# A change to a kernel

A Trainium2 kernel in raw Bass. Each change is traced through the code before it is run; then its result is given, and at the end why.

## The inputs

From the reference program:

~~~python
D_MODEL = 1024
BATCH = 1
SEQ = 256
DEPTH = 2
N_A_LAYERS = DEPTH // 2
N_B_LAYERS = DEPTH - N_A_LAYERS
MLSTM_HEADS = 4
MLSTM_INNER = 2 * D_MODEL
MLSTM_HEAD_DIM = MLSTM_INNER // MLSTM_HEADS
CONV_WIDTH = 4
MLSTM_CHUNK = 128
ATTN_HEADS = 16
ATTN_HEAD_DIM = D_MODEL // ATTN_HEADS
MOBA_BLOCK = 256
MOBA_TOPK = 3
MOBA_QCHUNK = 32
N_EXPERTS = 16
N_GROUPS = 4
EXPERTS_PER_GROUP = N_EXPERTS // N_GROUPS
MOE_TOPK = 2
D_FF_EXPERT = 512
MOE_ROW_BLOCK = 256
DEEPNORM_ALPHA = (2.0 * DEPTH) ** 0.25
DEEPNORM_BETA = (8.0 * DEPTH) ** -0.25
LN_EPS = 1e-5
N_MOD_PER_LAYER = 6
D_FF = 2816
FFN_RESID = 0.5
EPS = 1e-6
GM_WIDTH = 512
GM_GROUPS = 4
GM_GROUP_DIM = GM_WIDTH // GM_GROUPS
GM_CHUNK = 128
MLA_HEADS = 8
MLA_Q_RANK = 384
MLA_KV_RANK = 256
MLA_NOPE = 64
MLA_ROPE = 32
MLA_QK_DIM = MLA_NOPE + MLA_ROPE
MLA_V = 64
MLA_WIDTH = MLA_HEADS * MLA_V
ROPE_THETA = 10000.0
Q_BLOCK = 128
SSD_HEADS = 8
SSD_HEAD_DIM = 64
SSD_INNER = SSD_HEADS * SSD_HEAD_DIM
SSD_GROUPS = 2
def setup_inputs(seed=0):
    out = dict(first_inputs(seed))
    for name, value in second_inputs(seed + 1).items():
        if name != "x":
            out[name + "_2"] = value
    return out
def setup_inputs(seed=0):
    import zlib
    import numpy as np
    out = dict(_drawn_inputs(seed))
    spreads = {}
    factors = {'a_gn_g': 8.0,
     'a_skip': 8.0,
     'gm_v_norm_2': 7.39,
     'mla_q_norm_2': 8.0,
     'mla_kv_norm_2': 5.56,
     'mla_q_gain_2': 8.0,
     'mla_k_gain_2': 8.0,
     'ssd_conv_b_2': 3.019}
    for name, (base, spread) in spreads.items():
        noise = np.random.default_rng([zlib.crc32(name.encode()), seed]).standard_normal(out[name].shape)
        drawn = base * np.exp(spread * noise) if base else spread * noise
        out[name] = __import__('jax').numpy.asarray(drawn.astype(out[name].dtype))
    for name, factor in factors.items():
        out[name] = (out[name] * factor).astype(out[name].dtype)
    return out
~~~

## The kernel

This version passes the check below. Parts that the changes do not touch are left out, as marked.

~~~python
from contextlib import ExitStack
import numpy as np
import concourse.bass as bass
from concourse import mybir
F32 = mybir.dt.float32
F32R = mybir.dt.float32r
I32 = mybir.dt.int32
ALU = mybir.AluOpType
ACT = mybir.ActivationFunctionType
AX = mybir.AxisListType
P = 128
T = 256
TT = T // P
D = 1024
DC = D // P
DEPTH = 2
# ... lines 17 to 25 left out
CONV = 4
PAD = CONV - 1
# ... lines 28 to 34 left out
GMW = 512
GMG = 4
QR = 384
KVR = 256
MH = 8
NOPE = 64
ROPE = 32
HR = ROPE // 2
QK = NOPE + ROPE
MV = 64
SH = 8
SHD = 64
SI = SH * SHD
SG = 2
XBC = SI + 2 * SG * P
O_U, O_V, O_CQ, O_CKV, O_KR = 0, GMW, 2 * GMW, 2 * GMW + QR, 2 * GMW + QR + KVR
O_Z = O_KR + ROPE
O_XBC = O_Z + SI
# ... lines 53 to 84 left out
        self.sem, self.seen = sem, {}
    def upto(self, who, n=1):
        self.seen[who] = self.seen.get(who, 0) + n
        return self.seen[who]
def build(nc, A, out):
    ctx = ExitStack()
    with ctx:
# ... lines 92 to 97 left out
        H = sb("H", [P, DC, T])
# ... lines 99 to 102 left out
        SQ = sb("SQ", [P, DC, T])
        pcol = sb("pcol", [P, 4, P])
        ident = sb("ident", [P, P])
        ones = sb("ones", [P, P])
        upper = sb("upper", [P, TT, T])
        neg_st = sb("neg_st", [P, TT, T])
        neg_qk = sb("neg_qk", [P, TT, T])
# ... lines 110 to 113 left out
        gmw = sb("gmw", [P, DEPTH, GMG, P])
        bsb = sb("bsb", [P, DEPTH, GMG, P])
# ... lines 116 to 130 left out
        eps_rms = sb("eps_rms", [P, 1])
        one_c = sb("one_c", [P, 1])
        nrm = sb("nrm", [P, 2, T])
        sm = sb("sm", [P, 540])
# ... lines 135 to 155 left out
        def view(off, *shape, parts=P):
            n = int(np.prod(shape))
            v = arena[0:parts, off:off + n]
            if len(shape) == 2:
                return v.rearrange("p (a b) -> p a b", a=shape[0])
            if len(shape) == 3:
                return v.rearrange("p (a b c) -> p a b c", a=shape[0], b=shape[1])
            return v
        col = {}
        for t, rows in enumerate(TABLE):
# ... lines 166 to 169 left out
        def vec(name, i):
            t, r = col[name]
            return pcol[:, t, r + i:r + i + 1]
# ... lines 173 to 191 left out
        h_ready = Signal(sem("h_ready"))
# ... lines 193 to 199 left out
        pad_cleared = Signal(sem("pad_cleared"))
# ... lines 201 to 237 left out
        vsq_ready = Signal(sem("vsq_ready"))
        vn_ready = Signal(sem("vn_ready"))
        sp_ready = Signal(sem("sp_ready"))
        qksq_ready = Signal(sem("qksq_ready"))
# ... lines 242 to 244 left out
        lat_ready = Signal(sem("lat_ready"))
# ... lines 246 to 259 left out
        def bank_of(name):
            return bank[uses[name] % 4]
        def full(name):
            k = uses[name]
            return bank_full[k % 4], k // 4 + 1
        def drained(name):
            k = uses[name]
            return bank_drained[k % 4], k // 4 + 1
# ... lines 268 to 346 left out
        yA, yB, yC = (view(1024 * i, 4, T) for i in range(3))
        zs = view(3072, 4, T)
        xb = view(4096, 8, PAD + T)
        xv = view(6168, 8, T)
        us = view(8216, 4, T)
        vn = view(9240, TT, GMW)
        cq = view(10264, 3, T)
        ckv = view(11032, 2, T)
        krs = view(11544, TT, ROPE)
        wT = view(11608, GMG, P)
# ... lines 357 to 359 left out
        Kt = view(O2 + 1536, TT, MH, QK)
        qksq = view(O2 + 3072, 1536)
# ... lines 362 to 373 left out
        def _(pe):
            mm = nc.tensor.matmul
            def fill(name):
                k = len(uses)
                uses[name] = k
                if k >= 4:
                    pe.wait_ge(bank_drained[k % 4], k // 4)
                return bank[k % 4]
            def filled(name, ins):
                ins.then_inc(bank_full[uses[name] % 4], 1)
# ... lines 384 to 390 left out
            def used_by(name):
                freed[-1] = full(name)
            def product(name, w, rhs, fresh=None, part=P):
                b = fill(name)
                n = w.shape[1]
                for k in range(n):
                    if fresh is not None:
                        pe.wait_ge(fresh.sem, fresh.upto("pe"))
                    last = mm(b[0:part, 0:T], w[:, k, :], rhs[:, k, :], start=(k == 0), stop=(k == n - 1))
                filled(name, last)
# ... lines 401 to 417 left out
            def column_sums(name, src, n, fresh=None, moved=None):
                b = fill(name)
                for k in range(n):
                    if fresh is not None:
                        pe.wait_ge(fresh.sem, fresh.upto("pe"))
                    if moved is not None:
                        pe.wait_ge(*drained(f"{moved}{k}"))
                    last = mm(b[:, 0:T], ones[:, :], src[:, k, :], start=(k == 0), stop=(k == n - 1))
                filled(name, last)
# ... lines 427 to 636 left out
            def moe(l):
# ... lines 638 to 648 left out
                def unit(i, odd, n, k, cols):
                    u = u0 + PAIR_UNITS * odd + n
                    pe.wait_ge(w_landed[u % WSLOTS], i * (48 * 2 * PAIR_UNITS // WSLOTS) + 48 * (u // WSLOTS + 1))
                    return wring[:, u % WSLOTS, 0:k * cols].rearrange("p (k n) -> p k n", k=k)
# ... lines 653 to 738 left out
            def attention(tag, heads, q_of, k_of, v_of):
                def scores(h):
                    b = fill(f"{tag}.s{h}")
                    mm(b[:, 0:P], q_of(h)[:, 0:P], k_of(h)[:, 0:P], start=True, stop=True)
                    filled(f"{tag}.s{h}", mm(b[:, T:2 * T], q_of(h)[:, P:T], k_of(h), start=True, stop=True))
                def turn(h):
                    pe.wait_ge(prob_ready.sem, prob_ready.upto("pe"))
                    b = fill(f"{tag}.p{h}")
                    E = Es[h % 3]
                    nc.tensor.transpose(b[:, 0:P], E[:, 0, 0:P], ident[:, :])
                    nc.tensor.transpose(b[:, P:T], E[:, 1, 0:P], ident[:, :])
                    filled(f"{tag}.p{h}", nc.tensor.transpose(b[:, T + P:2 * T], E[:, 1, P:T], ident[:, :]))
                def values(h):
                    pe.wait_ge(*drained(f"{tag}.p{h}"))
                    b = fill(f"{tag}.o{h}") if h % 2 == 0 else bank_of(f"{tag}.o{h - 1}")
                    r = 64 * (h % 2)
                    mm(b[r:r + 64, 0:T], v_of(h, 0), PTs[h % 2][:, 0, :], start=True, stop=False)
                    last = mm(b[r:r + 64, P:T], v_of(h, 1), PTs[h % 2][:, 1, P:T], start=False, stop=True)
                    if h % 2:
                        filled(f"{tag}.o{h - 1}", last)
                for it in range(heads + 3):
                    if it < heads:
                        scores(it)
                    if 2 <= it < heads + 2:
                        turn(it - 2)
                    if it >= 3:
                        values(it - 3)
# ... lines 766 to 802 left out
            routing(1)
            moe(1)
            layer_norm("ln11")
            for l in range(DEPTH):
                rms_norm(f"f1{l}")
                swiglu(f"f1{l}")
                rms_norm(f"mx{l}")
# ... lines 810 to 832 stand in the diff
                    product(f"{t}ckv{m}", w[:, :, m * P:(m + 1) * P], H)
# ... lines 834 to 847 stand in the diff
                b = fill(f"{t}dt")
                for i in range(TT):
                    for k in range(DC):
                        last = mm(b[:, i * SH:(i + 1) * SH], H[:, k, i * P:(i + 1) * P], w[:, k, 512:512 + SH],
# ... lines 852 to 875 stand in the diff
                    for g in range(2):
                        token_major(f"{t}q{i}.{g}", i, w[:, :, g * 4 * QK:(g + 1) * 4 * QK], cq, 4 * QK)
                used_by(f"{t}q1.1")
                w = unit("ukv", KVR // P, MH * (NOPE + MV))
                pe.wait_ge(lat_ready.sem, lat_ready.upto("pe"))
                for i in range(TT):
# ... lines 882 to 887 stand in the diff
                        b = fill(f"{t}{name}{c}")
                        for h in range(2):
                            for i in range(TT):
# ... lines 891 to 896 stand in the diff
                attention(f"{t}mla", MH, lambda h: QT[0:QK, h, :], lambda h: KT[0:QK, h, :],
                          lambda h, i: Vt[:, i, h * MV:(h + 1) * MV])
                pe.wait_ge(conv_ready.sem, conv_ready.upto("pe", 8))
                for i in range(TT):
                    b = fill(f"{t}xs{i}")
                    for c in range(4):
                        last = nc.tensor.transpose(b[:, c * P:(c + 1) * P], xv[:, c, i * P:(i + 1) * P], ident[:, :])
# ... lines 904 to 964 left out
        def _(act):
            f = nc.scalar.activation
            def evac(name, dst, src=None, func=ACT.Copy, last=True, **kw):
                act.wait_ge(*full(name))
                ins = f(dst, bank_of(name)[0:dst.shape[0], 0:T] if src is None else src, func, **kw)
                if last:
                    ins.then_inc(drain_sem(name), 1)
# ... lines 972 to 978 left out
            with nc.allow_non_contiguous_dma(reason="small tables"):
# ... lines 980 to 986 left out
                act.dma_start(gmw[:, :, :, :], A["gm_w_s_2"].rearrange("l g t s -> t l g s")).then_inc(small_landed, 16)
                act.dma_start(bsb[:, :, :, :], A["gm_b_s_2"].partition_broadcast(P)).then_inc(small_landed, 16)
# ... lines 989 to 997 left out
            f(cT[:, :, :], pcol[:, t, r:r + DC].unsqueeze(2).broadcast_to([P, DC, 32]), ACT.Silu).then_inc(c_ready, 1)
# ... lines 999 to 1003 left out
            def conv_silu(m, dst, bias, n):
                act.wait_ge(conv_summed.sem, conv_summed.upto("act"))
                f(dst[:, m, :], dst[:, m, :], ACT.Silu, bias=vec(bias, n)).then_inc(conv_ready.sem, 1)
            act.wait_ge(pad_cleared.sem, pad_cleared.upto("act"))
# ... lines 1008 to 1021 left out
            def softplus_tail(e, u):
                act.wait_ge(abs_ready.sem, abs_ready.upto("act"))
                f(e, e, ACT.Exp, scale=-1.0).then_inc(aexp_ready.sem, 1)
                act.wait_ge(plus_one.sem, plus_one.upto("act"))
                f(u, u, ACT.Ln).then_inc(ln_ready.sem, 1)
            ucol = sm[:, 0:TT * NH]
            for h in range(NH):
# ... lines 1029 to 1048 left out
                f(W[:, 1, P:T], W[:, 1, P:T], ACT.Exp, bias=ucol[:, NH + h:NH + h + 1]).then_inc(wexp_ready.sem, 1)
            act.wait_ge(hc_ready.sem, hc_ready.upto("act"))
            f(hsq, hm, ACT.Square).then_inc(hsq_ready.sem, 1)
            evac(f"gvar{NH - 1}", nrm[:, 0, :], func=ACT.Sqrt, scale=1.0 / DH, bias=eps_ln[:, :])
            def high(phase, q):
# ... lines 1054 to 1058 left out
                if q >= WBUFS:
                    act.wait_ge(*full(tiles[q - WBUFS][0]))
                f(part_tile(wt_hi, phase, q).bitcast(F32R), raw_tile(phase, q), ACT.Copy).then_inc(wt_hi_ready, 1)
            def squares(fresh, moved=None):
                for k in range(DC):
                    if moved is None:
                        act.wait_ge(fresh.sem, fresh.upto("act"))
                    else:
                        act.wait_ge(*drained(f"{moved}{k}"))
                    f(SQ[:, k, :], X[:, k, :], ACT.Square).then_inc(squared.sem, 1)
# ... lines 1069 to 1074 left out
            def routing(l):
                act.wait_ge(*drained(f"logits{l}"))
                f(sm[:, 32:64], sm[:, 32:64], ACT.Exp).then_inc(router_exp.sem, 1)
# ... lines 1078 to 1080 left out
            def moe(l):
                for n in range(2):
                    evac(f"xg{l}.{n}", XG[:, 4 * n:4 * n + 4, :].rearrange("p k s -> p (k s)"), bank_of(f"xg{l}.{n}")[:, :])
                def move(i, odd, step, dst, func=ACT.Copy):
                    act.wait_ge(*pair_full(l, i, odd, step))
                    f(dst, pair_bank(l, i, odd, step)[:, :], func).then_inc(pair_drain_sem(l, i, odd, step), 1)
# ... lines 1087 to 1096 left out
                with act.If(flag > 0):
# ... lines 1098 to 1103 left out
                    with act.Fori(0, NE) as e:
                        for n in range(FE // HB):
                            act.wait_ge(over_up[l], e * (FE // HB) + n + 1)
                            f(sg_o, bank[1][:, 0:T], ACT.Silu).then_inc(over_silu[l], 1)
            def swiglu(tag, n):
# ... lines 1109 to 1114 left out
                def step(i, j, ahead=2):
                    k = k0 + j
                    act.wait_ge(bank_full[k % 4], i + k // 4 + 1)
                    f(sg[:, j % 2, :], bank[k % 4][:, 0:T], ACT.Silu).then_inc(silu_ready.sem, 1)
# ... lines 1119 to 1126 left out
                for k in range(DC):
                    act.wait_ge(h_ffn_ready.sem, h_ffn_ready.upto("act"))
                    f(h_hi[:, k, :].bitcast(F32R), H[:, k, :], ACT.Copy).then_inc(h_hi_ready.sem, 1)
# ... lines 1130 to 1142 left out
            def attention(tag, heads, o):
                def exps(h):
                    act.wait_ge(score_ready.sem, score_ready.upto("act"))
                    S, E, c = Ss[h % 2], Es[h % 3], 64 + 8 * (h % 2)
                    f(E[:, 0, 0:P], S[:, 0, 0:P], ACT.Exp, bias=sm[:, c:c + 1], accum_out=sm[:, c + 2:c + 3])
                    f(E[:, 1, :], S[:, 1, :], ACT.Exp, bias=sm[:, c + 1:c + 2], accum_out=sm[:, c + 3:c + 4]) \
                        .then_inc(prob_exp.sem, 1)
                def turned(h):
                    name = f"{tag}.p{h}"
                    evac(name, PTs[h % 2][:, 0, :], last=False)
                    evac(name, PTs[h % 2][:, 1, P:T], bank_of(name)[:, T + P:2 * T])
                for it in range(heads + 3):
                    if it < heads:
                        exps(it)
                    if 2 <= it < heads + 2:
                        turned(it - 2)
                    if it >= 4 and it % 2 == 0:
                        evac(f"{tag}.o{it - 4}", o[:, (it - 4) // 2, :])
# ... lines 1161 to 1175 left out
            attention("moba", AH, oa)
            layer_norm("ln10")
            routing(1)
            moe(1)
            layer_norm("ln11")
            for l in range(DEPTH):
                rms_norm(f"f1{l}")
# ... lines 1183 to 1196 stand in the diff
                for m in range(2):
                    evac(f"{t}ckv{m}", ckv[:, m, :], last=False)
# ... lines 1199 to 1214 stand in the diff
                             bank_of(f"{t}q{i}.{g}")[:, 0:4 * QK])
                qkb = [sm[:, 96:112], sm[:, 112:128]]
                for n, src in enumerate((Qt, Kt)):
                    if n:
                        for i in range(TT):
                            for g in range(2):
                                b = bank_of(f"{t}kv{i}.{g}")[:, :].rearrange("p (h d) -> p h d", h=4)
                                evac(f"{t}kv{i}.{g}", Kt[:, i, 4 * g:4 * g + 4, 0:NOPE], b[:, :, 0:NOPE], last=False)
                                evac(f"{t}kv{i}.{g}", Vt[:, i, 4 * g * MV:(4 * g + 4) * MV].rearrange("p (h d) -> p h d", h=4),
                                     b[:, :, NOPE:NOPE + MV])
                    if n:
                        act.wait_ge(qksq_ready.sem, qksq_ready.upto("act"))
                    for i in range(TT):
# ... lines 1228 to 1244 stand in the diff
                    evac(f"{t}ss{h}", Eh[h % 2][:, 0, :], last=False, func=ACT.Exp)
                    evac(f"{t}ss{h}", Eh[h % 2][:, 1, P:T], b[:, T + P:2 * T], func=ACT.Exp)
                    f(x_hi[:, h, :].bitcast(F32R), H[:, h, :], ACT.Copy).then_inc(x_hi_ready.sem, 1)
                    if h >= SH - 2:
                        high(f"merge{l}", h - (SH - 2))
                for c in range(4):
                    act.wait_ge(yz_ready.sem, yz_ready.upto("act"))
                    f(SQ[:, c, :], yC[:, c, :], ACT.Square).then_inc(ysilu_ready.sem, 1)
# ... lines 1253 to 1256 left out
                for n in range(NB):
                    for m in range(DC):
# ... lines 1259 to 1261 left out
                        if m == 0:
                            if n == 0:
                                act.wait_ge(sp_ready.sem, sp_ready.upto("act"))
                            elif n == 1:
                                for h in range(0, MH, 2):
                                    act.wait_ge(*drained(f"{t}mla.o{h}"))
                            else:
                                act.wait_ge(yc_ready.sem, yc_ready.upto("act"))
                            if n:
                                act.wait_ge(*full(f"{t}br{n - 1}.{DC - 1}"))
                            f(y_hi[:, :, :].bitcast(F32R), (yA, yB, yC)[n], ACT.Copy).then_inc(y_hi_ready.sem, 1)
# ... lines 1273 to 1287 left out
        def _(dve):
            v = nc.vector
            tt, ts, stt = v.tensor_tensor, v.tensor_scalar, v.scalar_tensor_tensor
            steps = [0]
            def link(ins):
                ins.then_inc(dve_steps, 1)
                steps[0] += 1
                dve.wait_ge(dve_steps, steps[0])
            def moved(name, ins):
                ins.then_inc(drain_sem(name), 1)
            def rows(ap, n):
                return ap.unsqueeze(1).broadcast_to([ap.shape[0], n, ap.shape[1]])
            def each(ap, n):
                return ap.unsqueeze(2).broadcast_to([ap.shape[0], ap.shape[1], n])
            for t, entries in enumerate(TABLE):
                n = sum(m for _, m in entries)
                dve.wait_ge(*full(f"table{t}"))
                moved(f"table{t}", v.tensor_copy(pcol[:, t, 0:n], bank_of(f"table{t}")[:, 0:n]))
            for kk in range(DC // 2):
                dve.wait_ge(*full(f"x{kk}"))
# ... lines 1308 to 1313 left out
            v.memset(xm[:, :, 0:PAD], 0.0).then_inc(pad_cleared.sem, 1)
            dve.wait_ge(pad_cleared.sem, pad_cleared.upto("dve"))
            def ada(n):
                dve.wait_ge(*full(f"adaT{n}"))
                src = bank_of(f"adaT{n}")[:, :].rearrange("p (m g c) -> p m g c", m=4, g=4)[:, :, :, 0]
# ... lines 1319 to 1336 left out
            def scale_residual():
                dve.wait_ge(h_ready.sem, h_ready.upto("dve", DC))
# ... lines 1339 to 1341 left out
            def conv(src, dst, m, taps):
                link(ts(dst[:, m, :], src[:, m, 0:T], taps[0], None, ALU.mult))
                for j in range(1, CONV):
                    ins = stt(dst[:, m, :], src[:, m, j:j + T], taps[j], dst[:, m, :], ALU.mult, ALU.add)
                    if j < CONV - 1:
                        link(ins)
                ins.then_inc(conv_summed.sem, 1)
# ... lines 1349 to 1358 left out
            def log1p_exp(e, u, d, z):
# ... lines 1360 to 1362 left out
                ts(z, d, 0.0, None, ALU.is_equal).then_inc(plus_one.sem, 1)
# ... lines 1364 to 1373 left out
            stt(lrow[7], lrow[1], -1.0, lrow[1], ALU.mult, ALU.max).then_inc(abs_ready.sem, 1)
# ... lines 1375 to 1571 left out
            def swiglu(tag, n):
# ... lines 1573 to 1595 left out
                for k in range(DC):
                    dve.wait_ge(h_hi_ready.sem, h_hi_ready.upto("dve"))
                    tt(h_lo[:, k, :].bitcast(F32R), H[:, k, :], h_hi[:, k, :], ALU.subtract).then_inc(h_lo_ready.sem, 1)
# ... lines 1599 to 1610 left out
            def attention(tag, heads, score):
                for i in range(2):
                    last = v.memset(Ss[i][:, 0, P:T], NEG)
                link(last)
                def scores(h):
                    name, c, S = f"{tag}.s{h}", 64 + 8 * (h % 2), Ss[h % 2]
                    dve.wait_ge(*full(name))
                    b = bank_of(name)
                    score(h, S[:, 0, 0:P], b[:, 0:P], 0, P)
                    moved(name, score(h, S[:, 1, :], b[:, T:2 * T], 1, T))
                    dve.wait_ge(*drained(name))
                    link(v.tensor_reduce(sm[:, c + 4:c + 6], S, AX.X, ALU.max))
                    ts(sm[:, c:c + 2], sm[:, c + 4:c + 6], -1.0, None, ALU.mult).then_inc(score_ready.sem, 1)
                def normed(h):
                    c, E = 64 + 8 * (h % 2), Es[h % 3]
                    dve.wait_ge(prob_exp.sem, prob_exp.upto("dve"))
                    link(v.reciprocal(sm[:, c + 6:c + 8], sm[:, c + 2:c + 4]))
                    ts(E[:, 0, 0:P], E[:, 0, 0:P], sm[:, c + 6:c + 7], None, ALU.mult)
                    ts(E[:, 1, :], E[:, 1, :], sm[:, c + 7:c + 8], None, ALU.mult).then_inc(prob_ready.sem, 1)
                for it in range(heads + 1):
                    if it < heads:
                        scores(it)
                    if it >= 1:
                        normed(it - 1)
            def rotary_angles():
# ... lines 1636 to 1655 left out
                ts(cs, cs, lim, -lim, ALU.min, ALU.max).then_inc(rope_in.sem, 1)
# ... lines 1657 to 1663 left out
            for k in range(DC):
                ts(H2[:, k, :], X[:, k, :], kvmod(1, k), kvmod(0, k), ALU.mult, ALU.add).then_inc(h2_ready.sem, 1)
# ... lines 1666 to 1676 left out
            def half_step(tag):
                swiglu(tag, done[0] // STEPS)
                done[0] += STEPS
                dve.wait_ge(down_done.sem, done[0])
                for m in range(DC):
                    stt(X[:, m, :], ysum(m), 0.5, X[:, m, :], ALU.mult, ALU.add).then_inc(x_ready.sem, 1)
            for l in range(DEPTH):
                rms_norm(f"f1{l}", "ffn1", l, h_ffn_ready)
                half_step(f"f1{l}")
                rms_norm(f"mx{l}", "mix", l, h_ready)
# ... lines 1687 to 1726 stand in the diff
                if l == 0:
# ... lines 1728 to 1733 stand in the diff
                    link(v.reciprocal(ss, ss))
                    flat = src.rearrange("p i h d -> p (i h) d")
                    link(tt(flat, flat, each(ss, QK), ALU.mult))
                    link(tt(flat, flat, rows(gainb[:, n, l, :], TT * MH), ALU.mult))
                    for i in range(TT):
                        x1, x2 = src[:, i, :, NOPE:NOPE + HR], src[:, i, :, NOPE + HR:QK]
                        cs, sn = rows(trig[:, 0, i, :], MH), rows(trig[:, 1, i, :], MH)
                        for a, (x, c) in enumerate(((x1, cs), (x2, sn), (x2, cs), (x1, sn))):
                            last = tt(rt[a][:, i, :, :], x, c, ALU.mult)
                    link(last)
                    x1, x2 = src[:, :, :, NOPE:NOPE + HR], src[:, :, :, NOPE + HR:QK]
# ... lines 1745 to 1756 stand in the diff
                                          bank_of(f"{t}xs{i}")[:, :].rearrange("p (h d) -> p h d", h=SH),
                                          each(dtv[:, i, :], SHD), ALU.mult))
                for g in range(SG):
                    dve.wait_ge(*full(f"{t}cb{g}"))
                    b = bank_of(f"{t}cb{g}")
                    tt(CB[g][:, 0, :], b[:, 0:T], upper[:, 0, :], ALU.mult)
                    moved(f"{t}cb{g}", tt(CB[g][:, 1, P:T], b[:, T + P:2 * T], upper[:, 1, P:T], ALU.mult))
# ... lines 1764 to 1769 left out
                def output(c):
                    name = f"{t}y{2 * c}"
                    dve.wait_ge(*full(name))
                    moved(name, stt(yC[:, c, :], xv[:, c, :], dsk[:, l, c:c + 1], bank_of(name)[:, 0:T], ALU.mult, ALU.add))
                    dve.wait_ge(*drained(name))
                    tt(yC[:, c, :], yC[:, c, :], zs[:, c, :], ALU.mult).then_inc(yz_ready.sem, 1)
# ... lines 1776 to 1797 left out
                for n in range(NB):
# ... lines 1799 to 1805 left out
                    for m in range(DC):
                        name, gate = f"{t}br{n}.{m}", sig[n % 2][:, m, :]
                        dve.wait_ge(*full(name))
# ... lines 1809 to 1822 left out
                for m in range(DC):
                    dve.wait_ge(*full(f"{t}o{m}"))
# ... lines 1825 to 1830 left out
        def _(sp):
            nxt = [0]
            def slot_free(u):
                if u >= WSLOTS:
                    sp.wait_ge(*freed[u - WSLOTS])
            def load(tag, *pieces):
                u = nxt[0]
                nxt[0] += 1
                assert tags[u] == tag, (tags[u], tag)
                slot_free(u)
                o = 0
                for n, (src, k) in enumerate(pieces):
                    cols = src.shape[1]
                    inc = 48 - 16 * (len(pieces) - 1) if n == 0 else 16
                    sp.dma_start(wring[:, u % WSLOTS, o:o + k * cols].rearrange("p (k n) -> p k n", k=k),
                                 src.rearrange("(k p) n -> p k n", p=P)).then_inc(w_landed[u % WSLOTS], inc)
                    o += k * cols
            def ada(n):
                load(f"ada{n}", (A["w_ada"][:, n * 512:(n + 1) * 512], DC))
            def swiglu(tag, sources):
                u0, d0 = nxt[0], freed[nxt[0]][1] - 1
                assert tags[u0] == f"{tag}.0"
                def step(i, j):
# ... lines 1854 to 1859 left out
                    sp.dma_start(wring[:, u, 2 * o:2 * o + D], wd).then_inc(w_landed[u], 16)
# ... lines 1861 to 1864 left out
                with sp.Fori(1, turns) as i:
                    for j in range(BODY):
                        sp.wait_ge(w_lo_ready[2], i * BODY + (d0 + j + 1 - BODY))
                        step(i, j)
                for j in range(rest):
                    sp.wait_ge(w_lo_ready[2], turns * BODY + d0 + j + 1 - BODY)
                    step(turns, j)
                nxt[0] += STEPS
            def moe(l):
# ... lines 1874 to 1876 left out
                def pair(i, odd):
                    for n in range(PAIR_UNITS):
# ... lines 1879 to 1881 left out
                        else:
                            back, of = divmod(n - WSLOTS, PAIR_UNITS)
                            sp.wait_ge(*pair_full(l, i, odd + back, ("g", "u", "d1")[of // 2]))
                        src, e = mats[n // 2], 2 * odd + n % 2
# ... lines 1886 to 1892 left out
                sp.wait_ge(flagged, l + 1)
                flag = sp.value_load(over_flag[0:1, l:l + 1], min_val=0, max_val=1)
                with sp.If(flag > 0):
                    sp.wait_ge(*freed[nxt[0] - 1])
# ... lines 1897 to 1902 left out
                    with sp.Fori(1, NE) as e:
                        sp.wait_ge(over_down[l], e * (FE // HB))
                        expert(bass.ds(e, 1))
                    sp.wait_ge(over_down[l], NE * (FE // HB))
# ... lines 1907 to 1925 left out
            for name, src, o in (("k", A["b_w_kv"], 0), ("v", A["b_w_kv"], D), ("q", A["b_wq"][0], 0)):
                for n in range(2):
                    load(f"b{name}{n}", (src[:, o + n * 512:o + (n + 1) * 512], DC))
            for n in range(2):
                load(f"bo{n}", (A["b_wo"][0][:, n * 512:(n + 1) * 512], DC))
            moe(1)
# ... lines 1932 to 1942 stand in the diff
                        load(f"{t}g{n}.{hf}", (w[:, o:o + 512], DC))
                    load(f"{t}br{n}", (A["w_branch_2"][l, n], 4))
                for hf in range(2):
                    load(f"{t}o{hf}", (A["w_out_2"][l][:, hf * 512:(hf + 1) * 512], DC))
                swiglu(f"f2{l}", ffn(A["ffn2_w_in_2"][l], A["ffn2_w_out_2"][l]))
            assert nxt[0] == len(tags)
            for i in range(TT):
                for hf in range(2):
                    sp.wait_ge(*drained(f"out{i}.{hf}"))
            sp.dma_start(out[0].rearrange("(i p) d -> p i d", p=P), xo).then_inc(out_landed, 16)
            sp.wait_ge(out_landed, 16)
# ... lines 1954 to 1957 left out
            def link(ins):
                ins.then_inc(pool_steps, 1)
                n_steps[0] += 1
                pool.wait_ge(pool_steps, n_steps[0])
# ... lines 1962 to 2008 left out
~~~

## The check

Each version is built for the chip and then run in the instruction-level simulator with its race detector on. The run must end, and the outputs must be finite and agree with the reference within bounds. A version can fail by a data race, a semaphore race, a deadlock, NaN or inf, wrong values, a read of memory that it has not written, or a refusal by the build. The simulator fills memory that was never written with NaN and refuses most reads of bytes that still belong to an earlier tile. The race detector takes semaphore waits and drains, with what follows from them, as order. Queue order serves between TensorE's matmuls and transposes, except in the row-tile case below; on another engine it does not order a compute instruction's write after an earlier compute instruction's read, whatever the distance. It also counts as data races, when nothing orders them, two engines on one PSUM bank and 32-partition quadrant, reads included; two matmuls from different row tiles of one tiling mode into one bank and quadrant; and two Pool instructions in which different Q7 cores both read or both write the same 16 partitions, the cores being counted from each operand's start partition. A wait on an engine's compute instruction covers its earlier compute instructions. Most reads of SBUF or PSUM bytes last written under another tensor's name are refused, padding included.

## Change 1, to the kernel above

~~~diff
--- before.py
+++ after.py
@@ -810,23 +810,15 @@
                 t = f"m{l}."
                 def unit(tag, k, n):
                     return weights(t + tag)[:, 0:k * n].rearrange("p (k n) -> p k n", k=k)
-                w = unit("u", DC, GMW)
-                for m in range(4):
-                    product(f"{t}u{m}", w[:, :, m * P:(m + 1) * P], H, h_ready if m == 0 else None)
-                used_by(f"{t}u3")
                 def token_major(name, i, w, src, n):
                     b = fill(name)
                     for k in range(w.shape[1]):
                         last = mm(b[:, 0:n], src[:, k, i * P:(i + 1) * P], w[:, k, :],
                                   start=(k == 0), stop=(k == w.shape[1] - 1))
                     filled(name, last)
-                w = unit("v", DC, GMW)
-                for i in range(TT):
-                    token_major(f"{t}v{i}", i, w, H, GMW)
-                used_by(f"{t}v1")
                 w = unit("cq", DC, QR)
                 for m in range(QR // P):
-                    product(f"{t}cq{m}", w[:, :, m * P:(m + 1) * P], H)
+                    product(f"{t}cq{m}", w[:, :, m * P:(m + 1) * P], H, h_ready if m == 0 else None)
                 used_by(f"{t}cq2")
                 w = unit("ckv", DC, KVR + ROPE)
                 for m in range(KVR // P):
@@ -834,14 +826,16 @@
                 for i in range(TT):
                     token_major(f"{t}kr{i}", i, w[:, :, KVR:KVR + ROPE], H, ROPE)
                 used_by(f"{t}kr1")
-                w = unit("z", DC, SI)
-                for m in range(4):
-                    product(f"{t}z{m}", w[:, :, m * P:(m + 1) * P], H)
-                used_by(f"{t}z3")
                 w = unit("xbc0", DC, 512)
                 for m in range(4):
                     product(f"{t}xbc{m}", w[:, :, m * P:(m + 1) * P], H)
                 used_by(f"{t}xbc3")
+                for m in range(3):
+                    pe.wait_ge(*drained(f"{t}cq{m}"))
+                column_sums(f"{t}cqms", SQ, 3)
+                for m in range(2):
+                    pe.wait_ge(*drained(f"{t}ckv{m}"))
+                column_sums(f"{t}ckvms", SQ[:, 3:5, :], 2)
                 w = unit("xbc1", DC, 512 + SH)
                 for m in range(4):
                     product(f"{t}xbc{4 + m}", w[:, :, m * P:(m + 1) * P], H)
@@ -852,24 +846,6 @@
                                   start=(k == 0), stop=(k == DC - 1))
                 filled(f"{t}dt", last)
                 used_by(f"{t}dt")
-                for m in range(3):
-                    pe.wait_ge(*drained(f"{t}cq{m}"))
-                column_sums(f"{t}cqms", SQ, 3)
-                for m in range(2):
-                    pe.wait_ge(*drained(f"{t}ckv{m}"))
-                column_sums(f"{t}ckvms", SQ[:, 3:5, :], 2)
-                b = fill(f"{t}wT")
-                for g in range(GMG):
-                    last = nc.tensor.transpose(b[:, g * P:(g + 1) * P], gmw[:, l, g, :], ident[:, :])
-                filled(f"{t}wT", last)
-                pe.wait_ge(*drained(f"{t}wT"))
-                pe.wait_ge(vn_ready.sem, vn_ready.upto("pe"))
-                for g in range(GMG):
-                    b = fill(f"{t}sp{g}")
-                    for i in range(TT):
-                        last = mm(b[:, i * P:(i + 1) * P], vn[:, i, g * P:(g + 1) * P], wT[:, g, :],
-                                  start=True, stop=True)
-                    filled(f"{t}sp{g}", last)
                 w = unit("uq", QR // P, MH * QK)
                 pe.wait_ge(lat_ready.sem, lat_ready.upto("pe"))
                 for i in range(TT):
@@ -882,6 +858,18 @@
                     for g in range(2):
                         token_major(f"{t}kv{i}.{g}", i, w[:, :, g * 512:(g + 1) * 512], ckv, 512)
                 used_by(f"{t}kv1.1")
+                b = fill(f"{t}wT")
+                for g in range(GMG):
+                    last = nc.tensor.transpose(b[:, g * P:(g + 1) * P], gmw[:, l, g, :], ident[:, :])
+                filled(f"{t}wT", last)
+                w = unit("u", DC, GMW)
+                for m in range(4):
+                    product(f"{t}u{m}", w[:, :, m * P:(m + 1) * P], H)
+                used_by(f"{t}u3")
+                w = unit("v", DC, GMW)
+                for i in range(TT):
+                    token_major(f"{t}v{i}", i, w, H, GMW)
+                used_by(f"{t}v1")
                 for name, src in (("qT", Qt), ("kT", Kt)):
                     pe.wait_ge(qkrot_ready.sem, qkrot_ready.upto("pe"))
                     for c in range(MH // 2):
@@ -891,6 +879,18 @@
                                 o = h * T + i * P
                                 last = nc.tensor.transpose(b[0:QK, o:o + P], src[:, i, 2 * c + h, :], ident[:, :])
                         filled(f"{t}{name}{c}", last)
+                w = unit("z", DC, SI)
+                for m in range(4):
+                    product(f"{t}z{m}", w[:, :, m * P:(m + 1) * P], H)
+                used_by(f"{t}z3")
+                pe.wait_ge(*drained(f"{t}wT"))
+                pe.wait_ge(vn_ready.sem, vn_ready.upto("pe"))
+                for g in range(GMG):
+                    b = fill(f"{t}sp{g}")
+                    for i in range(TT):
+                        last = mm(b[:, i * P:(i + 1) * P], vn[:, i, g * P:(g + 1) * P], wT[:, g, :],
+                                  start=True, stop=True)
+                    filled(f"{t}sp{g}", last)
                 for name in ("qT", "kT"):
                     for c in range(MH // 2):
                         pe.wait_ge(*drained(f"{t}{name}{c}"))
@@ -1183,14 +1183,6 @@
                 swiglu(f"f1{l}", 2 * l)
                 rms_norm(f"mx{l}")
                 t = f"m{l}."
-                for m in range(4):
-                    evac(f"{t}u{m}", us[:, m, :], func=ACT.Gelu)
-                for i in range(TT):
-                    evac(f"{t}v{i}", vn[:, i, :], bank_of(f"{t}v{i}")[:, :], ACT.Gelu)
-                for i in range(TT):
-                    act.wait_ge(*drained(f"{t}v{i}"))
-                    last = f(qksq[:, i * GMW:(i + 1) * GMW], vn[:, i, :], ACT.Square, accum_out=sm[:, 80 + i:81 + i])
-                last.then_inc(vsq_ready.sem, 1)
                 for m in range(3):
                     evac(f"{t}cq{m}", cq[:, m, :], last=False)
                     evac(f"{t}cq{m}", SQ[:, m, :], func=ACT.Square)
@@ -1199,16 +1191,13 @@
                     evac(f"{t}ckv{m}", SQ[:, 3 + m, :], func=ACT.Square)
                 for i in range(TT):
                     evac(f"{t}kr{i}", krs[:, i, :], bank_of(f"{t}kr{i}")[:, 0:ROPE])
+                act.wait_ge(pad_cleared.sem, pad_cleared.upto("act"))
                 for m in range(4):
-                    evac(f"{t}z{m}", zs[:, m, :], func=ACT.Silu)
-                act.wait_ge(pad_cleared.sem, pad_cleared.upto("act"))
-                for m in range(8):
                     evac(f"{t}xbc{m}", xb[:, m, PAD:PAD + T])
-                act.wait_ge(vsq_ready.sem, vsq_ready.upto("act"))
-                f(sm[:, 80:82], sm[:, 80:82], ACT.Sqrt, scale=1.0 / GMW, bias=eps_rms[:, :]).then_inc(vsq_ready.sem, 1)
-                vsq_ready.upto("act")
                 evac(f"{t}cqms", nrm[:, 0, :], func=ACT.Sqrt, scale=1.0 / QR, bias=eps_rms[:, :])
                 evac(f"{t}ckvms", nrm[:, 1, :], func=ACT.Sqrt, scale=1.0 / KVR, bias=eps_rms[:, :])
+                for m in range(4, 8):
+                    evac(f"{t}xbc{m}", xb[:, m, PAD:PAD + T])
                 for i in range(TT):
                     for g in range(2):
                         evac(f"{t}q{i}.{g}", Qt[:, i, 4 * g:4 * g + 4, :].rearrange("p h d -> p (h d)"),
@@ -1228,17 +1217,34 @@
                         for g in range(2):
                             act.wait_ge(*drained(f"{t}{'kv' if n else 'q'}{i}.{g}"))
                     f(qksq, src.rearrange("p i h d -> p (i h d)"), ACT.Square).then_inc(qkss_ready.sem, 1)
+                    if n:
+                        for m in range(2):
+                            evac(f"{t}u{m}", us[:, m, :], func=ACT.Gelu)
                     act.wait_ge(qkstd_ready.sem, qkstd_ready.upto("act"))
                     f(qkb[n], qkb[n], ACT.Sqrt, scale=1.0 / QK, bias=eps_rms[:, :]).then_inc(qkstd_ready.sem, 1)
                     qkstd_ready.upto("act")
+                for m in range(2, 4):
+                    evac(f"{t}u{m}", us[:, m, :], func=ACT.Gelu)
+                softplus_tail(sm[:, 144:160], sm[:, 160:176])
+                for i in range(TT):
+                    evac(f"{t}v{i}", vn[:, i, :], bank_of(f"{t}v{i}")[:, :], ACT.Gelu)
+                squares_of_v = view(0, TT, GMW)
+                for i in range(TT):
+                    act.wait_ge(*drained(f"{t}v{i}"))
+                    last = f(squares_of_v[:, i, :], vn[:, i, :], ACT.Square, accum_out=sm[:, 80 + i:81 + i])
+                last.then_inc(vsq_ready.sem, 1)
+                act.wait_ge(vsq_ready.sem, vsq_ready.upto("act"))
+                f(sm[:, 80:82], sm[:, 80:82], ACT.Sqrt, scale=1.0 / GMW, bias=eps_rms[:, :]).then_inc(vsq_ready.sem, 1)
+                vsq_ready.upto("act")
                 for name, dst in (("qT", QT), ("kT", KT)):
                     for c in range(MH // 2):
                         evac(f"{t}{name}{c}", dst[0:QK, 2 * c:2 * c + 2, :],
                              bank_of(f"{t}{name}{c}")[0:QK, :].rearrange("p (h t) -> p h t", h=2))
-                attention(f"{t}mla", MH, yB)
+                for m in range(4):
+                    evac(f"{t}z{m}", zs[:, m, :], func=ACT.Silu)
                 for m in range(8):
                     conv_silu(m, xv, "conv_b2", 8 * l + m)
-                softplus_tail(sm[:, 144:160], sm[:, 160:176])
+                attention(f"{t}mla", MH, yB)
                 for h in range(SH):
                     act.wait_ge(*full(f"{t}ss{h}"))
                     b = bank_of(f"{t}ss{h}")
@@ -1687,40 +1693,24 @@
                 t = f"m{l}."
                 v.memset(xb[:, :, 0:PAD], 0.0).then_inc(pad_cleared.sem, 1)
                 dve.wait_ge(pad_cleared.sem, pad_cleared.upto("dve"))
-                dve.wait_ge(vsq_ready.sem, vsq_ready.upto("dve", 2))
-                link(v.reciprocal(sm[:, 80:82], sm[:, 80:82]))
-                for i in range(TT):
-                    last = ts(vn[:, i, :], vn[:, i, :], sm[:, 80 + i:81 + i], None, ALU.mult)
-                last.then_inc(vn_ready.sem, 1)
                 x8, a8, u8 = sm[:, 128:144], sm[:, 144:160], sm[:, 160:176]
                 dtv, da = sm[:, 416:432].rearrange("p (i h) -> p i h", i=TT), sm[:, 432:448].rearrange("p (i h) -> p i h", i=TT)
+                for name, src, n, gain, r in (("cq", cq, 3, "qn", 0), ("ckv", ckv, 2, "kvn", 1)):
+                    dve.wait_ge(*drained(f"{t}{name}ms"))
+                    link(v.reciprocal(nrm[:, r, :], nrm[:, r, :]))
+                    for m in range(n):
+                        last = stt(src[:, m, :], src[:, m, :], vec(gain, l * n + m), nrm[:, r, :], ALU.mult, ALU.mult)
+                    last.then_inc(lat_ready.sem, 1)
+                for i in range(TT):
+                    dve.wait_ge(*drained(f"{t}kr{i}"))
+                    last = v.tensor_copy(Kt[:, i, :, NOPE:QK], rows(krs[:, i, :], MH))
+                last.then_inc(qksq_ready.sem, 1)
                 dve.wait_ge(*full(f"{t}dt"))
                 moved(f"{t}dt", tt(x8.rearrange("p (i h) -> p i h", i=TT),
                                    bank_of(f"{t}dt")[:, 0:TT * SH].rearrange("p (i h) -> p i h", i=TT),
                                    rows(dtb[:, l, :], TT), ALU.add))
                 dve.wait_ge(*drained(f"{t}dt"))
                 stt(a8, x8, -1.0, x8, ALU.mult, ALU.max).then_inc(abs_ready.sem, 1)
-                for name, src, n, gain, r in (("cq", cq, 3, "qn", 0), ("ckv", ckv, 2, "kvn", 1)):
-                    dve.wait_ge(*drained(f"{t}{name}ms"))
-                    link(v.reciprocal(nrm[:, r, :], nrm[:, r, :]))
-                    for m in range(n):
-                        last = stt(src[:, m, :], src[:, m, :], vec(gain, l * n + m), nrm[:, r, :], ALU.mult, ALU.mult)
-                    last.then_inc(lat_ready.sem, 1)
-                dve.wait_ge(*full(f"{t}wT"))
-                moved(f"{t}wT", tt(wT, bank_of(f"{t}wT")[:, :].rearrange("p (g t) -> p g t", g=GMG),
-                                   rows(upper[:, 0, 0:P], GMG), ALU.mult))
-                for g in range(GMG):
-                    dve.wait_ge(*full(f"{t}sp{g}"))
-                    moved(f"{t}sp{g}", stt(yA[:, g, :].rearrange("p (i t) -> p i t", i=TT),
-                                           bank_of(f"{t}sp{g}")[:, 0:T].rearrange("p (i t) -> p i t", i=TT),
-                                           vec("gmv", l * GMG + g), rows(bsb[:, l, g, :], TT), ALU.mult, ALU.add))
-                    dve.wait_ge(*drained(f"{t}sp{g}"))
-                    last = tt(yA[:, g, :], yA[:, g, :], us[:, g, :], ALU.mult)
-                last.then_inc(sp_ready.sem, 1)
-                for i in range(TT):
-                    dve.wait_ge(*drained(f"{t}kr{i}"))
-                    last = v.tensor_copy(Kt[:, i, :, NOPE:QK], rows(krs[:, i, :], MH))
-                last.then_inc(qksq_ready.sem, 1)
                 for m in range(8):
                     dve.wait_ge(*drained(f"{t}xbc{m}"))
                     conv(xb, xv, m, [vec("conv_w2", (l * CONV + j) * 8 + m) for j in range(CONV)])
@@ -1728,6 +1718,10 @@
                     dve.wait_ge(rope_ready.sem, rope_ready.upto("dve"))
                 for n, src in enumerate((Qt, Kt)):
                     ss = sm[:, 96 + 16 * n:112 + 16 * n]
+                    if n:
+                        dve.wait_ge(*full(f"{t}wT"))
+                        moved(f"{t}wT", tt(wT, bank_of(f"{t}wT")[:, :].rearrange("p (g t) -> p g t", g=GMG),
+                                           rows(upper[:, 0, 0:P], GMG), ALU.mult))
                     dve.wait_ge(qkss_ready.sem, qkss_ready.upto("dve"))
                     v.tensor_reduce(ss, qksq.rearrange("p (h d) -> p h d", d=QK), AX.X, ALU.add).then_inc(qkstd_ready.sem, 1)
                     dve.wait_ge(qkstd_ready.sem, qkstd_ready.upto("dve", 2))
@@ -1745,12 +1739,25 @@
                     tt(x1, rt[0], rt[1], ALU.subtract)
                     tt(x2, rt[2], rt[3], ALU.add).then_inc(qkrot_ready.sem, 1)
                 dve.wait_ge(qkrot_ready.sem, qkrot_ready.upto("dve", 2))
-                attention(f"{t}mla", MH, lambda h, dst, b, i, n: stt(dst, b, QK ** -0.5, neg_qk[:, i, 0:n], ALU.mult, ALU.add))
                 dve.wait_ge(abs_ready.sem, abs_ready.upto("dve"))
                 log1p_exp(a8, u8, sm[:, 176:192], sm[:, 400:416])
                 link(stt(sm[:, 416:432], x8, 0.0, u8, ALU.max, ALU.add))
                 dve.wait_ge(consts_derived, 1)
                 link(tt(da, dtv, rows(alb[:, l, :], TT), ALU.mult))
+                dve.wait_ge(vsq_ready.sem, vsq_ready.upto("dve", 2))
+                link(v.reciprocal(sm[:, 80:82], sm[:, 80:82]))
+                for i in range(TT):
+                    last = ts(vn[:, i, :], vn[:, i, :], sm[:, 80 + i:81 + i], None, ALU.mult)
+                last.then_inc(vn_ready.sem, 1)
+                for g in range(GMG):
+                    dve.wait_ge(*full(f"{t}sp{g}"))
+                    moved(f"{t}sp{g}", stt(yA[:, g, :].rearrange("p (i t) -> p i t", i=TT),
+                                           bank_of(f"{t}sp{g}")[:, 0:T].rearrange("p (i t) -> p i t", i=TT),
+                                           vec("gmv", l * GMG + g), rows(bsb[:, l, g, :], TT), ALU.mult, ALU.add))
+                    dve.wait_ge(*drained(f"{t}sp{g}"))
+                    last = tt(yA[:, g, :], yA[:, g, :], us[:, g, :], ALU.mult)
+                last.then_inc(sp_ready.sem, 1)
+                attention(f"{t}mla", MH, lambda h, dst, b, i, n: stt(dst, b, QK ** -0.5, neg_qk[:, i, 0:n], ALU.mult, ALU.add))
                 for i in range(TT):
                     dve.wait_ge(*full(f"{t}xs{i}"))
                     moved(f"{t}xs{i}", tt(xdt[:, i, :].rearrange("p (h d) -> p h d", h=SH),
@@ -1932,11 +1939,13 @@
             for l in range(DEPTH):
                 swiglu(f"f1{l}", ffn(A["ffn1_w_in_2"][l], A["ffn1_w_out_2"][l]))
                 t, w = f"m{l}.", A["w_in_2"][l]
-                for tag, o, n in (("u", O_U, GMW), ("v", O_V, GMW), ("cq", O_CQ, QR), ("ckv", O_CKV, KVR + ROPE),
-                                  ("z", O_Z, SI), ("xbc0", O_XBC, 512), ("xbc1", O_XBC + 512, 512 + SH)):
+                for tag, o, n in (("cq", O_CQ, QR), ("ckv", O_CKV, KVR + ROPE), ("xbc0", O_XBC, 512),
+                                  ("xbc1", O_XBC + 512, 512 + SH)):
                     load(t + tag, (w[:, o:o + n], DC))
                 load(t + "uq", (A["mla_w_uq_2"][l], QR // P))
                 load(t + "ukv", (A["mla_w_ukv_2"][l], KVR // P))
+                for tag, o in (("u", O_U), ("v", O_V), ("z", O_Z)):
+                    load(t + tag, (w[:, o:o + 512], DC))
                 for n in range(NB):
                     for hf in range(2):
                         o = O_G + n * D + hf * 512
~~~

### Trace

1. Hunks in order.
 - PE hunks 1 and 2: units u, v and z leave the front, `h_ready` moves to cq0, and cqms/ckvms go between xbc3 and xbc4.
 - PE hunk 3: the wT and sp blocks leave the slot after dt.
 - PE hunks 4 and 5: wT, u, v come after kv; z and sp come after kT.
 - ACT hunks: u, v, z evacuations, the v squares (now into `view(0, TT, GMW)`), `softplus_tail` and `conv_silu` move; xbc is split 4+4.
 - DVE hunks: latents and the rope copy come first, then dt, conv, rotation (wT inside n=1), log1p, vn, sp, attention.
 - SP hunk: load order becomes cq, ckv, xbc0, xbc1, uq, ukv, u, v, z.

2. Load order against use. PE calls `unit` in the order cq, ckv, xbc0, xbc1, uq, ukv, u, v, z, and SP loads in that order. The question is `assert tags[u] == tag`. `used_by` sets `freed[-1]`, and `uses` is filled while PE is emitted, which suggests that `tags` is also appended there; its definition is left out. Widths agree: GMW and SI are both 512, so `w[:, o:o + 512]` gives the same columns for u, v and z. Units and fills per layer keep their number, so the constants of the f2 loop stay in phase. Each moved unit keeps its own `used_by` before the next unit.

3. Bank rotation. Relative indices of the fills: cq 0-2, ckv 3-4, kr 5-6, xbc0-3 7-10, cqms 11, ckvms 12, xbc4-7 13-16, dt 17, q 18-21, kv 22-25, wT 26, u 27-30, v 31-32, qT 33-36, kT 37-40, z 41-44, sp 45-48. Fill k needs k-4 drained.
 - First trips: xbc0 (7) needs ckv0; cqms (11) needs xbc0, which ACT evacuates after `pad_cleared`, given by the first DVE instruction of the block. ACT's order is xbc0-3, cqms, ckvms, xbc4-7, the same as PE's.
 - xbc6 (15) needs cqms drained, and ACT does that before xbc4. dt (17) needs xbc4. q1.1 (21) needs dt, which DVE drains after both latents and the kr copies, none of which needs q. No cycle there.

4. Middle trips, where the engines interleave most.
 - DVE finishes dt and conv, waiting only for xbc drains, then takes n=0 and waits for `qkss_ready`. ACT gives it after the q evacuations, then does the Sqrt after DVE's reduce.
 - At n=1 ACT evacuates kv, which lets wT (26, needing kv0.0 at 22) fill. DVE's `dve.wait_ge(*full(f"{t}wT"))` sits after n=0, whose reduce ACT already had. It is met.
 - u0-u2 need 23-25 (kv drains); u3 (30) needs wT drained by DVE at n=1. ACT takes u0, u1 before its `qkstd_ready` wait; these need only kv drains. DVE's reduce needs `qkss_ready`, incremented before u0. The wait closes.

5. Could `softplus_tail` in front of v block ACT? It needs `abs_ready` (early) and `plus_one`, from DVE's log1p after both rotations. Those need ACT's n=1 Sqrt, already issued. `dve.wait_ge(qkrot_ready...)` is DVE's own increments. Meanwhile PE is at qT0 (33, needing u2), qT1 (u3), qT2 (35, needing v0); it stalls there until ACT gets to v, and DVE's log1p needs nothing of PE. So ACT proceeds to v0, v1, squares, the Sqrt, then qT and kT.

6. Last trips. kT0 (37) needs qT0, z0 (41) needs kT0, and ACT evacuates qT, kT, z in that order. sp0 (45) needs z0 drained, wT drained and `vn_ready`; DVE gives `vn_ready` after `vsq_ready` at 2, which precedes qT on ACT. DVE drains sp before attention. ACT's `conv_silu` has `conv_summed` from earlier. Attention's first score fill needs sp0, drained by DVE. No cycle remains.

7. Semaphore counts. `vsq_ready` gets two increments a layer: the last square and the Sqrt; ACT waits for the first, then counts its own, and DVE asks for 2. The Sqrt cannot fire before its own wait, so values have one meaning. `qksq_ready` has one increment and one wait. `abs_ready` is raised once and waited on by ACT and DVE. Drains of bank 2 (22 ACT, 26 DVE, 30 ACT) are chained by fill waits.

8. The new scratch `squares_of_v` covers arena columns 0 to 1024, which is yA. Is anything live there? DVE's sp writes yA after `vsq_ready` 2, so the squares are done. In layer 1 the earlier readers of yA include ACT's `y_hi` copy and the residual split; ACT reaches the write only after full(cq0), which PE gives after `h_ready`, after the whole of layer 0's merge. The write after read is therefore ordered through other engines. The two squares write disjoint halves, and accum columns 80 and 81 lie outside attention's 64-79 and qkb's 96-127.

9. Readiness of each moved read.
 - us: DVE's `tt(yA, yA, us)` follows the `vsq_ready` wait, and ACT's u evacuations precede that increment.
 - vn: evacuated before the squares, scaled by DVE, read by PE behind `vn_ready`.
 - zs: written before `conv_silu`; PE's wait for eight `conv_ready` covers it, and DVE's `output` follows full(y), which PE gives later.
 - cq, ckv: DVE waits for the drained sums, which follow the copies on ACT. SQ is read after `drained(cq m)`, and the `last=False` copy goes before the incrementing Square.
 - nrm: ACT's cqms write follows a PE fill that waited all of `h_ready`, hence DVE's rms reads.
 - H: cq0 takes DC waits; later products follow on the same queue.

10. Arena lifetimes. us, vn and wT now live during the rotation and the QT, KT and Vt writes, where before they were dead. Known offsets: us 8216-9240, vn 9240-10264, wT to 12120. Qt, Kt and qksq stand at O2 offsets. QT, KT and `rt` are on left-out lines 362-373, and so is O2, and Vt is on a left-out line too; if one shared 8216-10264, vn would be clobbered. This cannot be settled from the printed lines. The move of the squares from qksq to yA suggests attention to overlaps, though it proves nothing. During attention itself the dead set is unchanged, with xb, cq, us and vn in it; zs and xv were live before as well.

11. Moved `conv_silu` writes xv in place after DVE's `conv_summed` for that m, and each conv step is linked. The rope copy writes Kt columns NOPE to QK, ACT only 0 to NOPE; ACT's full-width Square waits for `qksq_ready`. Operands keep engine-legal places: the new scratch is SBUF fp32, and PSUM is read by ACT or DVE only.

12. Weighing: every printed chain closes for deadlock, counts and ordering. The riskiest new access is the v-square write into yA, closed by `dve.wait_ge(vsq_ready.sem, vsq_ready.upto("dve", 2))`. The residue is unseen aliasing of QT, KT, Vt or `rt` with us and vn, which would show as a data race or wrong values, and the unseen `tags`. The forecast is a pass.

Verdict before the run: it passes the check (chance of passing: 72 in 100).

### Result

The version passed the check.

## Why change 1 passed

A near version deadlocked:

~~~text
DeadlockException: Deadlock detected!
simulate(): machine quiescent with 23 timeline(s) still parked — deadlock:
  core 0 I-11942: parked on SemWait { wait: SyncWait { sync_type: semaphore, id: 193, ant_name: Some("qkstd_ready"), wait_mode: sem_ge_imm, wait_value: Some(1), wait_reg: None }, receive_overhead_ns: 8 }
  core 0 I-15086: parked on SemWait { wait: SyncWait { sync_type: semaphore, id: 107, ant_name: Some("bank_full3"), wait_mode: sem_ge_imm, wait_value: Some(111), wait_reg: None }, receive_overhead_ns: 7 }
[cut]
~~~

From that version to this one:

~~~diff
--- before.py
+++ after.py
@@ -1715,11 +1715,12 @@
                     dve.wait_ge(*drained(f"{t}xbc{m}"))
                     conv(xb, xv, m, [vec("conv_w2", (l * CONV + j) * 8 + m) for j in range(CONV)])
-                dve.wait_ge(*full(f"{t}wT"))
-                moved(f"{t}wT", tt(wT, bank_of(f"{t}wT")[:, :].rearrange("p (g t) -> p g t", g=GMG),
-                                   rows(upper[:, 0, 0:P], GMG), ALU.mult))
                 if l == 0:
                     dve.wait_ge(rope_ready.sem, rope_ready.upto("dve"))
                 for n, src in enumerate((Qt, Kt)):
                     ss = sm[:, 96 + 16 * n:112 + 16 * n]
+                    if n:
+                        dve.wait_ge(*full(f"{t}wT"))
+                        moved(f"{t}wT", tt(wT, bank_of(f"{t}wT")[:, :].rearrange("p (g t) -> p g t", g=GMG),
+                                           rows(upper[:, 0, 0:P], GMG), ALU.mult))
                     dve.wait_ge(qkss_ready.sem, qkss_ready.upto("dve"))
                     v.tensor_reduce(ss, qksq.rearrange("p (h d) -> p h d", d=QK), AX.X, ALU.add).then_inc(qkstd_ready.sem, 1)
~~~

The near version broke at DVE's wait for wT. Change 1 puts PE's wT fill after the kv fills. On the trace's relative indices wT is fill 26, and `fill` waits until fill 22 (kv0.0) is drained. ACT drains kv only under `if n:` with n=1, after its n=0 line `act.wait_ge(qkstd_ready.sem, qkstd_ready.upto("act"))`. DVE's n=0 `tensor_reduce` raises that semaphore.

In the near version DVE waited for `full(f"{t}wT")` before the n loop, ahead of that reduce. DVE needed PE, PE needed ACT, and ACT needed DVE. The message shows `qkstd_ready` parked at 1, and `bank_full3` at 111, which by `k // 4 + 1` is fill 443. It names no engine or tile, so likely these are ACT at n=0 and DVE at wT.

Here the wait stands under `if n:` in DVE's loop. The n=0 reduce has gone, ACT passes n=0, evacuates kv and squares Kt, and wT can fill. DVE drains wT without needing u; u3 needs that drain, and ACT takes only u0 and u1 before its n=1 Sqrt. The rule comes from the code: a bank is refilled only after the fill four earlier is drained.

On a chip. No chip run of this version is shown, and a pass in the simulator leaves that open.

The trace in hindsight. The forecast was right. Step 4 decided it: it places the wT wait at n=1, after "n=0, whose reduce ACT already had", and wT behind kv0.0.

Steps 4, 10 and 11 hold false words, and step 7 likely does. Step 4: DVE finishes dt and conv "waiting only for xbc drains"; dt also waits for `full(f"{t}dt")`, and layer 0 then waits for `rope_ready`. Step 7: "Drains of bank 2 (22 ACT, 26 DVE, 30 ACT)"; if 443 is wT, as is likely, these are bank 3, since 443 % 4 = 3. The chain is unaffected. Step 10 puts O2 on left-out lines 362-373, but the printed `Kt` line above them already uses it. Step 10 also has us and vn live during the Vt writes and vn live during the rotation: ACT evacuates u and v after Vt, and v only after `softplus_tail`, whose `plus_one` DVE raises after both rotations. Step 11 says that each conv step is linked; the last is not, and raises `conv_summed` instead.

Steps 2 and 10 rested on left-out lines: `tags`, O2, QT, KT, Vt, `rt`, and also Qt's view, which step 10 places at O2. The pass settles these for the simulator.

To carry over. When a PSUM fill moves on one engine, find which drain frees its bank and what that draining engine waits for first; the consumer's wait for the fill must come after whatever of that it gives that engine.
